# A change to a kernel

A Trainium2 kernel in raw Bass. Each change is traced through the code before it is run; then its result is given, and at the end why.

## The inputs

From the reference program:

~~~python
D_MODEL = 1024
BATCH = 1
SEQ = 512
DEPTH = 2
GRID_W = 64
CTX_LEN = 256
HEAD_DIM = 64
N_HEADS_A = 8
N_KV_A = 2
N_HEADS_B = 8
N_KV_B = 2
BRANCH_WIDTH = 512
CONV_K = 3
WINDOW = 128
Q_BLOCK = 128
N_BRANCH = 3
N_EXPERTS = 16
EXPERT_HIDDEN = 1024
CAPACITY_FACTOR = 2
ROPE_BASE = 10000.0
EPS = 1e-6
NEG_INF = -1e30
KV_A = N_KV_A * HEAD_DIM
KV_B = N_KV_B * HEAD_DIM
KV_END = 2 * KV_A + 2 * KV_B
OFF_QA = KV_END
OFF_QB = OFF_QA + N_HEADS_A * HEAD_DIM
OFF_CONV = OFF_QB + N_HEADS_B * HEAD_DIM
OFF_GATE = OFF_CONV + 3 * BRANCH_WIDTH
PROJ_WIDTH = OFF_GATE + N_BRANCH * D_MODEL
DEPTH_2 = 1
A_HEADS = D_MODEL // (2 * HEAD_DIM)
A_KV_HEADS = max(1, A_HEADS // 4)
A_WINDOW = 128
B_HEADS = D_MODEL // (2 * HEAD_DIM)
B_PATTERNS = ((128, 1), (512, 4), (2048, 16))
BLOCK = 128
ROPE_THETA = 10000.0
NEG = -1e30
A_WIDTH = A_HEADS * HEAD_DIM
A_KV_WIDTH = A_KV_HEADS * HEAD_DIM
B_WIDTH = B_HEADS * HEAD_DIM
MIX_WIDTH = A_WIDTH + B_WIDTH
IN_WIDTH = sum(IN_SPLITS)
def setup_inputs(seed=0):
    out = dict(first_inputs(seed))
    for name, value in second_inputs(seed + 1).items():
        if name != "x":
            out[name + "_2"] = value
    return out
def setup_inputs(seed=0):
    import zlib
    import numpy as np
    out = dict(_drawn_inputs(seed))
    spreads = {}
    factors = {'ctx': 3.119,
     'g_mix': 4.549,
     'g_ffn': 5.887,
     'qg_a': 8.0,
     'kg_a': 8.0,
     'qg_b': 8.0,
     'kg_b': 8.0,
     'sink_b': 8.0,
     'norm_gain_2': 2.706,
     'q_norm_a_2': 8.0,
     'k_norm_a_2': 8.0,
     'sinks_a_2': 8.0,
     'q_norm_b_2': 8.0,
     'k_norm_b_2': 8.0}
    for name, (base, spread) in spreads.items():
        noise = np.random.default_rng([zlib.crc32(name.encode()), seed]).standard_normal(out[name].shape)
        drawn = base * np.exp(spread * noise) if base else spread * noise
        out[name] = __import__('jax').numpy.asarray(drawn.astype(out[name].dtype))
    for name, factor in factors.items():
        out[name] = (out[name] * factor).astype(out[name].dtype)
    return out
~~~

## The kernel

This version passes the check below. Parts that the changes do not touch are left out, as marked.

~~~python
from contextlib import ExitStack
import numpy as np
import concourse.bass as bass
from concourse import mybir
F32 = mybir.dt.float32
ALU = mybir.AluOpType
ACT = mybir.ActivationFunctionType
AX = mybir.AxisListType
P = 128
D = 1024
KD = D // P
NX, NC = 512, 256
NT = NX + NC
DEPTH = 2
HD = 64
# ... lines 16 to 20 left out
CX, CC = 2 * NX // E, 2 * NC // E
SCALE = HD ** -0.5
NEG = -1e30
CH = 256
RING = 6
MORE = 13
KV_END, OFF_QA, OFF_QB, OFF_CONV, OFF_GATE = 512, 512, 1024, 1536, 3072
# ... lines 28 to 34 stand in the diff
PROWS = (80, 92)
M_DIL, M_BAND, M_PREV, M_NEXT = 0, 4 * P, 2 * P, 4 * P
def constants():
    c = np.zeros((P, C_END), np.float32)
    c[:, C_ID:C_ID + P] = np.eye(P)
    for w in range(2):
# ... lines 41 to 51 stand in the diff
        dist = P * b + q - k
        count = ((dist >= 0) & (dist <= 128)) * 1 + ((dist >= 0) & (dist % 4 == 0)) + ((dist >= 0) & (dist % 16 == 0))
        c[:, C_MASK2 + M_DIL + n * P:C_MASK2 + M_DIL + (n + 1) * P] = np.where(
            count > 0, np.log(np.maximum(count, 1)) / SCALE, NEG)
    c[:, C_MASK2 + M_BAND:C_MASK2 + M_BAND + P] = np.where(k > q, 0, NEG)
    c[:, C_MASK2 + M_BAND + P:C_MASK2 + M_BAND + 2 * P] = np.where(k <= q, 0, NEG)
    c[:, C_MASK + M_PREV:C_MASK + M_PREV + P] = np.where(k >= q, 0, NEG)
    c[:, C_MASK + M_NEXT:C_MASK + M_NEXT + P] = np.where(k <= q, 0, NEG)
    c[:, C_IOTA:C_IOTA + NX] = np.arange(NX)
    n4 = HD // 4
    inv = np.float32(10000.0) ** (-np.arange(n4, dtype=np.float32) / np.float32(n4))
    t = np.arange(NX)
    ang = np.concatenate([(t // 64).astype(np.float32)[:, None] * inv, (t % 64).astype(np.float32)[:, None] * inv], 1)
    n2 = HD // 2
    inv2 = np.float32(10000.0) ** (-np.arange(n2, dtype=np.float32) / np.float32(n2))
# ... lines 67 to 75 stand in the diff
        self.sem, self.at = sem, {k: n + 1 for n, k in enumerate(keys)}
        assert len(self.at) == len(keys)
def program(nc, x, c, ctx_in, c_ctx, w_ada, b_ada, g_mix, g_ffn, w_in, qg_a, kg_a, qg_b, kg_b, sink_b, conv_w,
            w_branch, w_out, w_router, w_e_gate, w_e_up, w_e_down, norm_gain_2, w_in_2, q_norm_a_2, k_norm_a_2,
            sinks_a_2, q_norm_b_2, k_norm_b_2, w_out_2, consts, out):
    with ExitStack() as stack:
        def sb(name, shape):
            return stack.enter_context(nc.sbuf_tensor(name, shape, F32))
        def sem(name):
            return stack.enter_context(nc.semaphore(name))
        ps = stack.enter_context(nc.psum_tensor("ps", [P, 8 * 512], F32))
        ring = sb("ring", [P, RING, 8 * CH])
        xT = sb("xT", [P, KD, NT])
        hT = sb("hT", [P, KD * NT])
        merged = sb("merged", [P, KD * NT])
        qbuf = sb("qbuf", [P, 4 * NT])
        obuf = sb("obuf", [P, 8 * NT])
        kbuf = sb("kbuf", [P, 2 * NT])
        vbuf = sb("vbuf", [P, 2560])
        con = sb("con", [P, C_HELD])
# ... lines 96 to 99 left out
        epsn = sb("epsn", [P, 2])
# ... lines 101 to 106 left out
        sqrs = sb("sq_rs", [P, 2 * NT])
        pr = sb("prob", [P, 4, NT])
# ... lines 109 to 125 left out
        half_rows = nc.dram_tensor("expert_sums_c", (2 * NC, D // 2), F32).ap()
        sums = {"x": nc.dram_tensor("expert_sums_x", (NX, D), F32).ap(), "c": half_rows.rearrange("(t h) f -> t (h f)", h=2)}
        clear = qbuf[:, 0:D]
        in_order = [nc.dram_tensor(f"expert_input_{w}", (D,), F32).ap() for w in ("shift", "scale")]
        apart = mod[:, 0, 0:2 * KD].rearrange("p (n k) -> p n k", n=2)
        sq, rs = sqrs[:, 0:NT], sqrs[:, NT:2 * NT]
# ... lines 132 to 140 stand in the diff
            "p (b k a) (g t) -> p b k a g t", b=2, k=2, g=2)
        mrow = [sq[:, n * CH:(n + 1) * CH] for n in (1, 2)]
        mrow2 = sq[:, CH:3 * CH].rearrange("p (w f) -> p w f", w=2)
        macc = [[vbuf[:, 0:D], vbuf[:, D:2 * D]],
                [kbuf[:, 0:D], pr[:].rearrange("p k t -> p (k t)")[:, 0:D]]]
        ADA_GROUPS = [(m, g) for m in range(DEPTH) for g in range(6) if (m, g) >= (0, 2)]
        rden_t = rs[:, 0:4 * P].rearrange("p (k t) -> p k t", k=4)
        turned = [b[:].rearrange("p (b k a g t) -> p b k a g t", b=2, k=6, a=2, g=2) for b in (merged, hT)]
        h3 = hT[:].rearrange("p (k t) -> p k t", k=KD)
        m3 = merged[:].rearrange("p (k t) -> p k t", k=KD)
        tok = merged[:].rearrange("p (t d) -> p t d", t=6)
        q3 = qbuf[:].rearrange("p (k t) -> p k t", k=4)
        o4 = obuf[:].rearrange("p (b k t) -> p b k t", b=2, k=4)
        k3 = kbuf[:].rearrange("p (k t) -> p k t", k=2)
# ... lines 155 to 158 left out
        q2a = qbuf[:, 0:4 * NX].rearrange("p (k t) -> p k t", k=4)
        q2b = merged[:, 8 * NX:12 * NX].rearrange("p (k t) -> p k t", k=4)
        sg2 = merged[:, 0:8 * NX].rearrange("p (k t) -> p k t", k=8)
        o2 = obuf[:, 0:8 * NX].rearrange("p (k t) -> p k t", k=8)
        k2b = obuf[:, 8 * NX:12 * NX].rearrange("p (k t) -> p k t", k=4)
        k2a = kbuf[:, 0:NX].rearrange("p (k t) -> p k t", k=1)
# ... lines 165 to 217 left out
        s_ident, s_const, s_param, s_x, s_rope2, s_router, s_out = (sem(n) for n in (
# ... lines 219 to 230 left out
        def units_first(l, br):
            units = []
            streams = [("x", i) for i in range(NX // P)] + ([("c", i) for i in range(NC // P)] if l == 0 else [])
            for st, i in streams:
                q0, mask = (i * P if st == "x" else NX + i * P), None
                if st == "c":
                    segs, lo, hi, tiles = [(0, NC, NX)], 0, NC, [4, 5]
                elif br == 0:
                    segs, lo, hi, tiles = [(0, NX, 0), (NX, NC, NX)], 0, NT, list(range(6))
                elif i == 0:
                    segs, lo, hi, tiles, mask = [(512, 2 * P, 0), (768, NC, NX)], 512, 1024, [0, 1, 4, 5], 3 * P
                else:
                    n = min(3, NX // P + 1 - i)
                    segs, lo, hi, mask = [(256, NC, NX), (512, n * P, (i - 1) * P)], 256, 512 + n * P, 0
                    tiles = [4, 5] + [i - 1 + m for m in range(n)]
# ... lines 246 to 261 left out
        UNITS = {l: units_first(l, 0) + units_first(l, 1) for l in range(DEPTH)}
# ... lines 263 to 266 left out
        def side_steps(l):
            steps, late = [], []
# ... lines 269 to 273 left out
            for m in range(4):
                for w in ("conv_c", "conv_x"):
                    for a in range(2 - l):
                        steps += [late + [("side", l, w, m, a, 0)]] + [[("side", l, w, m, a, q)] for q in range(1, (4, 2)[a])]
# ... lines 278 to 283 stand in the diff
            order, side = [], side_steps(l)
            for s in range(n + 2 + behind):
                p = s - behind
                banks = (len(units[p]["tiles"]) + 1) // 2 if 0 <= p < n else 0
                if s < n:
                    order.append(("S", l, s))
                if p % 4 == 3 and 3 <= p < n:
                    order.append(("Q", l, p // 4))
                if banks:
                    order.append(("T", l, p, 0))
                if side:
                    order += side.pop(0)
                if s < n:
                    order.append(("E", l, s))
                    if s % 4 == 3 and (l, units[s]["br"]) in SINK:
                        order.append(("K", l, s // 4))
                if banks > 1:
                    order.append(("T", l, p, 1))
                if p % 4 == 0 and p >= 4:
                    order.append(("R", l, p // 4 - 1))
                if p >= 2:
                    h, part = (p - 2) // 2, p % 2
                    if h < n // 2:
                        order.append(("V", l, h, part))
                        if part and h % 2:
                            order.append(("O", l, h // 2))
                if banks > 2:
                    order.append(("T", l, p, 2))
# ... lines 312 to 332 stand in the diff
                return jobs
            def long(j):
                return {"hsum": 0, "wsum": 0, "gate2": 2}.get(j[0], 1)
            assert not any(j[0] in SHORT for j in jobs)
            groups = [(m, g) for m in range(DEPTH) for g in range(6) if (m, g) >= (0, 2)]
            todo = [("acc",) + group + (q,) for group in groups for q in range(4)]
            count, passed, share = len(todo), 0, sum(map(long, jobs)) - 4
            order, due = [], []
            for j in jobs:
                order.append(j)
                passed += long(j)
                while due and due[0][0] <= passed:
                    order.append(due.pop(0)[1])
                while todo and (count - len(todo)) * share < passed * count:
                    k = todo.pop(0)
                    order.append(k)
                    if k[3] == 3:
                        due += [(passed + 2, ("rsum",) + k[1:3]), (passed + 3, ("adag",) + k[1:3])]
            assert not todo
            return order + [k for _, k in due]
        def tail_first():
# ... lines 354 to 363 left out
            jobs = [("rb", 0), x_job(0), ("rr", 0), c_job(0), x_job(1), x_logits(0), c_job(1), x_job(2), x_logits(1), c_logits(0)]
# ... lines 365 to 372 left out
        def tail_second():
            jobs = [("rb", 1), ("wout", 1, 0, "x"), ("rr", 1)]
# ... lines 375 to 378 left out
            return jobs + [("rep", 1, "x"), ("chosen", 1, "x")]
        def plan_layer(l):
            first = [("qk", l, "ka"), ("qk", l, "kb")] + [("qk", l, f"{w}{j}") for w in ("qa", "qb") for j in range(4)]
            if l == 1:
                first = first[2:4] + first[0:2] + first[4:]
            first += [("v", l, 0), ("v", l, 1)]
# ... lines 385 to 387 left out
            dense = conv + [(w, l, br, d) for br in (2, 0, 1) if br not in in_pairs for d in range(KD) for w in ("gate", "branch")]
            if pairs:
                dense[3:3] = [("wsum",) + pairs[0]]
                dense[2:2] = [("hsum", l)]
            for at, p in enumerate(pairs):
                dense += [("gate2",) + p] + [("wsum",) + q for q in pairs[at + 1:at + 2]]
                dense += [("branch", l, p[1], 2 * p[2] + m) for m in range(2)]
# ... lines 395 to 401 stand in the diff
            first += [("qk", 2, f"kb{j}") for j in range(4)] + [("qk", 2, f"qb{j}") for j in range(4)]
            first += [("v", 2, 1), ("v", 2, 2)] + [("silg", 2, d) for d in range(4)]
            return pipelined(2, first) + attention_order(2) + [("wt", 2, m, t) for m in range(4) for t in range(NX // P)]
        SEVEN = ("p1", "p6", "p5", "p7", "p2", "p4", "p3")
        PLAN = {0: plan_layer(0), 1: plan_layer(1), 2: plan_second()}
        PH = [(0, "mix"), (1, "mix"), (2, "mix")]
# ... lines 408 to 410 left out
        every = FIRST + [j for n in range(3) for j in PLAN[n]]
        def of(*kinds):
            return [j for j in every if j[0] in kinds]
        def event(name, keys):
            return Count(sem(name), keys)
        sq_ready = event("square_ready", [("n", 0, "mix", d) for d in range(KD)] + of("lg") + [("n", 2, "mix", d) for d in range(KD)])
# ... lines 417 to 419 left out
        xw_ready = event("mixed_in", of("wout"))
        rw_ready, diag_ready = event("router_scaled", of("rb")), event("router_bias_diag", of("rb"))
# ... lines 422 to 425 left out
        h_parts = [ph + (d, a) for ph in PH if ph[1] == "mix" for a in ((0, 512) if ph[0] < 2 else (0,)) for d in range(KD)]
        hpre = event("h_scaled", h_parts)
        h_ready = event("h_ready", h_parts)
        amp_ready = event("amplitude_ready", [(0, 0), (2, 0), (0, 1), (1, 0), (1, 1)])
        raw_scaled = event("raw_scaled", RAW)
        xT_ready, first_added = event("x_turned", list(range(1, KD, 2))), sem("first_squares_added")
        hs_of = {n: [j for j in PLAN[n] if j[0] == "hs"] for n in range(3)}
        rms_ready = event("root_ready", [("norm", 0, "mix")] + hs_of[0] + [("ss", 0, "x"), ("ss", 0, "c"), ("norm", 1, "mix", 0), ("norm", 1, "mix", NX)]
# ... lines 434 to 441 stand in the diff
        oc_ready = event("conv_ready", of("conv_b"))
        s_ready = event("scores_copied", [j + (a,) for j in of("S") for a in range(2)])
        p_ready = event("exp_ready", [j + (a,) for j in of("E") for a in range(2)])
        sd_ready = event("sink_shifted", of("K"))
        sx_ready = event("sink_exp_ready", of("K"))
        rc_ready = event("row_sum_inverted", of("Q"))
        bank_jobs = [of("T", "R")[r::2] for r in range(2)]
# ... lines 449 to 451 left out
        pv_done = event("values_summed", of("V"))
        oT_ready = event("outT_ready", of("O"))
        PAIR_FIRST = {l: next((j[1:] for j in PLAN[l] if j[0] == "gate2"), None) for l in range(DEPTH)}
        before_pair = {}
        for l in range(DEPTH):
            dense_jobs = [j for j in PLAN[l] if j[0] in ("gate2", "branch")]
            last = [None, None]
# ... lines 459 to 487 left out
        ROUNDS = E // QUAD
        job = {}
        used, parts = [0] * 5, [0] * 5
# ... lines 491 to 646 left out
        def paired(w, lo, jj):
            hs = [2 * jj, 4 + 2 * jj, 2 * jj + 1, 5 + 2 * jj]
# ... lines 649 to 751 left out
        for n, jobs in enumerate((FIRST + PLAN[0], PLAN[1], PLAN[2])):
# ... lines 753 to 764 left out
        def load_params(eng, l):
# ... lines 766 to 777 left out
            for n, g in enumerate((qg_a, kg_a, qg_b, kg_b)):
                for r in range(2):
                    param(prob[PQK + n:PQK + n + 1, l, r * HD:(r + 1) * HD], g[l:l + 1, :])
            param(sinks[:, l, :], sink_b[l].partition_broadcast(P))
            if l == 1:
                rows(PEXTRA, norm_gain_2[0])
                for n, g in enumerate((q_norm_a_2, k_norm_a_2, q_norm_b_2, k_norm_b_2)):
                    for r in range(2):
                        param(prob[PEXTRA + 8 + n:PEXTRA + 9 + n, 1, r * HD:(r + 1) * HD], g)
                param(sinks[:, 2, :], sinks_a_2[0].partition_broadcast(P))
# ... lines 788 to 799 stand in the diff
        def attn_bufs(l, br):
            if l < 2:
# ... lines 802 to 809 stand in the diff
                return pr_second[:, 2 * (p % 3) + a, 0:u["hi"] - u["lo"]]
            return pr[:, 2 * (p % 2) + a, 0:u["hi"] - u["lo"]]
        def stats(tile, t, u, a):
# ... lines 813 to 818 left out
        def turned_to(j):
            l, p, b = j[1:]
            n = min(2, len(UNITS[l][p]["tiles"]) - 2 * b)
            to = exps_of(l, p)[:, p // 2 % 2, 2 * b:2 * b + n, :, p % 2, :]
            at = TBANK[bank_of[j]]
            return to, ps[:, at:at + n * 256].rearrange("p (k a t) -> p k a t", k=n, a=2)
# ... lines 825 to 833 left out
        def _(pe):
# ... lines 835 to 849 left out
            def begin(key, slot=None):
                if slot is None:
                    slot, turn[0] = turn[0], (turn[0] + 1) % 3
                if slot == 2 and in_banks[0]:
                    for r in range(2):
                        pe.wait_ge(tb_done[r].sem, bank_at[r])
                    in_banks[0] = False
                n = used[slot]
                used[slot] += 1
                job[key] = [slot, n, None]
                if n:
                    pe.wait_ge(free[slot], n)
                return BANK[slot]
            def part(mm, key):
                slot = job[key][0]
                parts[slot] += 1
                mm.then_inc(full[slot], 1)
                job[key][2] = parts[slot]
# ... lines 868 to 881 left out
            def need(ev, key):
                pe.wait_ge(ev.sem, ev.at[key])
# ... lines 884 to 939 left out
            def run(j):
# ... lines 941 to 981 left out
                elif kind in ("qk", "conv_b", "gate", "silg", "branch", "wout"):
# ... lines 983 to 986 left out
                    if kind == "branch":
# ... lines 988 to 992 left out
                        product(j, None, w, q3 if br == 2 else o4[:, br], wd, 4)
                    elif kind == "wout":
# ... lines 995 to 997 left out
                        b = begin(j)
# ... lines 999 to 1001 left out
                    else:
                        product(j, (l, "mix"), w, h3, wd, KD)
                    chunk_end[cn] = (full[job[j][0]], job[j][2])
                elif kind == "v":
                    ck, m = chunk_of(j)
                    cn, slot = weights(ck)
                    n, nt = (P, 6) if l < 2 else (P, 4) if j[2] == 0 else (CH, 4)
                    b = begin(j)
                    for t in range(nt):
                        for k in range(KD):
                            mm = pe.matmul(ps[:, b + t * n:b + (t + 1) * n], h3[:, k, t * P:(t + 1) * P],
                                           ring3(slot)[:, k, m * P:m * P + n], start=k == 0, stop=k == KD - 1)
                    part(mm, j)
                    chunk_end[cn] = (full[job[j][0]], job[j][2])
                elif kind == "adf":
                    g, q = j[2:]
                    if q == 0:
                        pe.wait_ge(sil_ready, 1)
                        begin(j[:3], HEAD_SUMS)
                    b = BANK[HEAD_SUMS]
                    cn, slot = weights(j)
                    for k in range(2):
                        for r in range(4):
                            mm = pe.matmul(ps[32 * r:32 * (r + 1), b:b + CH], silc[:, 2 * q + k, :],
                                           ring3(slot, 2)[:, k, r * CH:(r + 1) * CH],
                                           start=q == 0 and k == 0, stop=q == 3 and k == 1, tile_position=(0, 32 * r))
# ... lines 1028 to 1113 left out
                elif kind == "affT":
                    t0, t1 = TILES_OF[j[2]]
                    b = begin(j, 0 if j[2] == "c" else None)
# ... lines 1117 to 1123 left out
                elif kind == "chosen":
                    need(picked, j[1:])
                    b = begin(j)
                    mm = spread_ranks(b, j[2])
                    part(mm, j)
# ... lines 1129 to 1145 stand in the diff
                    if first_of_branch(l, j[2]):
                        need(q_ready, last_rot(l, u["br"]))
                    b = [begin(j + (a,), a) for a in range(2)]
                    for n, (c0, w, k0) in enumerate(u["segs"]):
                        for a in range(2):
                            r = slice(a * HD, (a + 1) * HD)
# ... lines 1152 to 1160 left out
                    for n, m in enumerate(range(2 * j[3], min(2 * j[3] + 2, len(u["tiles"])))):
# ... lines 1162 to 1171 left out
                elif kind == "V":
                    h, late = j[2:]
# ... lines 1174 to 1179 left out
                    if not late:
                        for r in range(2):
                            last = [t for t in bank_jobs[r] if t[0] == "T" and t[1] == l and t[2] // 2 == h]
# ... lines 1183 to 1188 left out
                    tiles, own = u["tiles"], (l, u["br"]) == (2, 1)
                    steps = [(g, m, a) for g in (range(2) if own else (None,)) for m in range(len(tiles)) for a in range(2)]
                    cut = len(steps) // 4 * 2 or 1
                    for g, m, a in steps[cut:] if late else steps[:cut]:
                        r = slice(a * HD, (a + 1) * HD)
                        if own:
                            out_, exp_, col = ps[r, b + g * P:b + (g + 1) * P], exps[:, m, a, g, :], UNITS[l][2 * h + g]["vcols"][a]
                        else:
                            out_, exp_, col = ps[r, b:b + 2 * P], exps[:, m, a].rearrange("p g t -> p (g t)"), u["vcols"][a]
                        mm = pe.matmul(out_, v(tiles[m], col), exp_, start=m == 0, stop=m == len(tiles) - 1,
                                       tile_position=(0, a * HD))
# ... lines 1200 to 1343 left out
            def experts_second():
# ... lines 1345 to 1399 left out
                for step in PAIR_STEPS:
# ... lines 1401 to 1418 left out
                    for j in range(2):
                        for h in range(2):
                            for e in range(2):
                                s0 = pair * P + e * CX
                                to = ps[e * CX:(e + 1) * CX, b + h * 512:b + (h + 1) * 512]
                                if own[e] == IN_XT:
                                    to = to.rearrange("p (h f) -> p h f", h=2)
# ... lines 1426 to 1432 left out
            pe.wait_ge(s_ident, 16)
# ... lines 1434 to 1454 left out
        def _(sp):
            def load(n):
                slot = chunk_at[n][0]
                if chunk_prev[n] is not None:
                    done, value = chunk_end[chunk_prev[n]]
                    sp.wait_ge(done, value)
                if RING <= n - LOOPC[0] < RING + len(FIRST_PLACES):
                    done, value = chunk_end[LOOPC[0] - 1]
                    sp.wait_ge(done, value)
                    if slot == RING:
                        sp.wait_ge(rows_written[0, "x"], 64)
                        sp.wait_ge(rows_written[0, "c"], 32)
                elif second_first.get(slot) != n:
                    pass
                elif slot == IN_XT:
                    sp.wait_ge(hpre.sem, hpre.at[1, "mix", KD - 1, NX])
                elif slot == IN_KQ or slot == GAPS:
                    sp.wait_ge(acc_ready.sem, acc_ready.at[1, "x"])
                elif slot == MIDDLE - 1:
                    sp.wait_ge(xw_ready.sem, xw_ready.at["wout", 1, KD - 1, "x"])
                elif slot == MIDDLE:
                    sp.wait_ge(rows_written[1, "x"], 64)
                elif MIDDLE < slot <= SCRATCH:
                    sp.wait_ge(chosen_ready.sem, chosen_ready.at[1, "x"])
                    sp.wait_ge(rows_landed[1, "x"], 32)
                elif slot >= RING:
                    sp.wait_ge(gate_used.sem, gate_used.at["branch", 1, 1, KD - 1])
                for at, src in chunks[n]:
# ... lines 1483 to 1489 left out
                    sp.dma_start(dst, src).then_inc(w_full[slot], 16)
            def write_rows(l, st, a, e):
                for t in range(a, e):
# ... lines 1493 to 1504 stand in the diff
            write_rows(0, "x", 0, 2)
            load(LOOPC[0] + 3)
            write_rows(0, "x", 2, 4)
# ... lines 1508 to 1513 left out
            later = ONCE_AT.index(23)
# ... lines 1515 to 1523 left out
            for j in of("wt"):
                m, t = j[2:]
                sp.wait_ge(out_added.sem, out_added.at[j])
                sp.dma_start(out[0, t * P:(t + 1) * P, m * CH:(m + 1) * CH], xtok[t][:, m, :]).then_inc(s_out, 16)
            sp.wait_ge(s_out, 16 * len(of("wt")))
        @block.gpsimd
        def _(pool):
# ... lines 1531 to 1535 left out
            def fetch_rows(l, i, groups):
                for g in groups:
                    m = 2 * i + g if g < 2 else 8 + i
                    pool.indirect_dma_start(gathered[l][g], None, rows[l, "xxc"[g]],
                                            bass.IndirectOffsetOnAxis(idx[:, m:m + 1], 0)).then_inc(rows_landed[l, "xxc"[g]], 16)
# ... lines 1541 to 1555 left out
            def bring_back():
                for t in range(NT // P):
                    st, r = ("x", t * P) if t < NX // P else ("c", t * P - NX)
                    pool.dma_start(back[t], sums[st][r:r + P, :]).then_inc(s_back, 16)
# ... lines 1560 to 1563 left out
            pool.wait_ge(q_ready.sem, q_ready.at["rot", 0, "ka"])
            for t in range(NT // P):
                st, r = ("x", t * P) if t < NX // P else ("c", t * P - NX)
                pool.dma_start(sums[st][r:r + P, :], clear).then_inc(s_zeroed, 16)
            for l in range(DEPTH):
                if l == 1:
# ... lines 1570 to 1578 left out
                    pool.dma_start(con[:, C_COS:C_HELD], consts[:, C_COS2:C_END]).then_inc(s_rope2, 16)
                    pool.dma_start(con[:, C_MASK:C_MASK + 6 * P], consts[:, C_MASK2:C_COS2]).then_inc(s_rope2, 16)
# ... lines 1581 to 1601 left out
        class Engine:
            def __init__(self, eng, step_sem):
                self.eng, self.step, self.n, self.phases = eng, step_sem, 0, 0
            def do(self, ins, ev=None, key=None):
                if ev is None:
                    self.n += 1
                    ins.then_inc(self.step, 1)
                    self.eng.wait_ge(self.step, self.n)
                else:
                    ins.then_inc(ev.sem, 1)
                    self.eng.wait_ge(ev.sem, ev.at[key])
            def need(self, ev, key):
                self.eng.wait_ge(ev.sem, ev.at[key])
            def read(self, key):
                slot, _, value = job[key]
                self.eng.wait_ge(full[slot], value)
                return BANK[slot]
            def release(self, key):
                self.eng.sem_inc(free[job[key][0]], 1)
# ... lines 1621 to 1625 left out
        def _(act):
            A = Engine(act, act_step)
            sc = nc.scalar
            def func(o, i, f, **kw):
                return sc.activation(o, i, f, **kw)
# ... lines 1631 to 1643 left out
            def root(to, key, w, n):
                b = A.read(key)
                A.do(func(to[:, 0:w], ps[:, b:b + w], ACT.Sqrt, bias=epsn[:, n == D:(n == D) + 1]), rms_ready, key)
                A.release(key)
# ... lines 1648 to 1672 left out
            def run(j):
                kind, l = j[0], j[1]
                if kind == "adf" and j[3] == 3:
                    b = A.read(j[:3])
                    A.do(sc.copy(mrow[j[2]], ps[:, b:b + CH]), ada_copied, j)
                    A.release(j[:3])
                elif kind == "ns":
                    root(rs, ("norm", 0, "mix"), NT, D)
                elif kind == "nc":
                    key = ("norm", 1, "mix", NX)
                    b = A.read(key)
                    A.do(func(rs[:, NX:NT], ps[:, b:b + NC], ACT.Sqrt, bias=epsn[:, 1:2]), rms_ready, key)
                    A.release(key)
                    norm((1, "mix"), NT, [(NX, NT)])
                elif kind == "rsum":
                    b = A.read(j)
                    A.read(group_turned[-1] if group_turned else FIRST[-2])
                    A.do(sc.copy(mrow2, ps[:, b:b + 2 * CH].rearrange("p (w f) -> p w f", w=2)), ada_copied, j)
                    A.release(j)
# ... lines 1692 to 1713 stand in the diff
                        A.do(sc.copy(v4[:, j[2]], ps[:, b:b + NT].rearrange("p (t f) -> p t f", f=P)), v_ready, j)
                    else:
                        n, f0 = (P, 0) if j[2] == 0 else (CH, P + CH * (j[2] - 1))
                        A.do(sc.copy(v2[:, :, f0:f0 + n], ps[:, b:b + 4 * n].rearrange("p (t f) -> p t f", f=n)), v_ready, j)
                    A.release(j)
                elif kind == "conv_c":
# ... lines 1720 to 1725 left out
                    A.release(j)
# ... lines 1727 to 1734 left out
                elif kind == "ss":
# ... lines 1736 to 1741 left out
                    sums = ps[:, b:b + 2 * (t1 - t0)].rearrange("p (t z) -> p t z", z=2)[:, :, 0]
# ... lines 1743 to 1811 left out
            def experts_first():
                def taken(p):
# ... lines 1814 to 1824 left out
                    elif kind == "inc":
                        for h in range(2):
                            d = 2 * n + h
                            ins = func(xs3[:, d, 2 * P:3 * P], ps[:, b + h * P:b + (h + 1) * P], ACT.Identity,
                                       bias=mod3[:, 0, SH2 + d, 1:2], scale=amp4[:, 0, 1, d, 1:2])
# ... lines 1830 to 1839 left out
                def squares(h, sides):
                    last = ROUNDS - 1
# ... lines 1842 to 1952 left out
        def _(dve):
# ... lines 1954 to 2006 left out
            def modulation_group(j):
                l, g = j[1:]
                b = V.read(j)
                bias = pv[:, l, PB_ADA + 8 * g:PB_ADA + 8 * (g + 1)].rearrange("p (r h) -> p r h", h=2)
# ... lines 2011 to 2023 left out
            def modulation_first(j):
                g = j[2]
                b = V.read(j)
                for h in range(2):
                    bias = pv[:, 0, PB_ADA + 8 * g + h:PB_ADA + 8 * (g + 1):2].unsqueeze(2).broadcast_to([P, 4, 2])
                    ins = v.tensor_tensor(mod3[:, 0, 8 * g + h:8 * (g + 1):2, :],
                                          ps[:, b + 8 * h:b + 8 * (h + 1)].rearrange("p (r w) -> p r w", w=2), bias, ALU.add)
# ... lines 2031 to 2034 left out
                V.release(j)
# ... lines 2036 to 2038 left out
                    V.do(v.tensor_scalar(amp4[:, 0, 0], amp4[:, 0, 0], D ** 0.5, None, ALU.mult), amp_ready, (0, 0))
            def scaled(ph, a, e, d0, d1):
                for d in range(d0, d1):
# ... lines 2042 to 2048 stand in the diff
                elif kind == "nc":
                    V.need(rms_ready, ("norm", 1, "mix", NX))
                    V.do(v.reciprocal(rs[:, NX:NT], rs[:, NX:NT]))
                    scaled((1, "mix"), NX, NT, 0, KD)
# ... lines 2053 to 2056 left out
                elif kind == "adft" and j[2] == 1:
                    modulation_first(j)
                    scaled((0, "mix"), 0, NX, 0, 2)
                elif kind == "adft":
                    modulation_first(j)
                    scaled((0, "mix"), 0, NX, 2, KD)
                    V.do(v.reciprocal(rs[:, NX:NT], rs[:, NX:NT]))
                    scaled((0, "mix"), NX, NT, 0, KD)
                elif kind == "pv":
# ... lines 2066 to 2068 left out
                    V.do(v.tensor_scalar(pv[:, 1, PEXTRA + 8:PEXTRA + 12], pv[:, 1, PEXTRA + 8:PEXTRA + 12], HD ** 0.5, None, ALU.mult))
                    V.do(v.tensor_scalar(nsink[:, :, :], sinks[:, :, :], -1.0, None, ALU.mult))
                    V.do(v.tensor_scalar(amp4[:, 2, 0, :, 0], pv[:, 1, PEXTRA:PEXTRA + KD], D ** 0.5, None, ALU.mult), amp_ready, (2, 0))
                elif kind == "qk":
                    b = V.read(j)
                    if j in RAW:
                        V.do(v.tensor_tensor(qk_dest(*j[1:])[:, 0:w], ps[:, b:b + w], rsn, ALU.mult), raw_scaled, j)
                    else:
                        V.need(qsq_ready, j)
                        V.do(v.tensor_copy(qk_dest(*j[1:])[:, 0:w], ps[:, b:b + w]))
                    V.release(j)
                    if j == RAW[0]:
                        for d in range(KD):
# ... lines 2082 to 2098 stand in the diff
                    m, half = j[2:]
                    a, e = ((0, 512), (512, NT))[half]
                    u, y = conv_u, q3[:, m]
                    tap = [pv[:, l, PCONV + 4 * t + m:PCONV + 4 * t + m + 1] for t in range(3)]
# ... lines 2103 to 2107 left out
                    V.release(j)
# ... lines 2109 to 2290 left out
                elif kind == "O":
# ... lines 2292 to 2294 left out
                    sums = ps[:, b:b + 512].rearrange("p (k t) -> p k t", k=4)
# ... lines 2296 to 2368 left out
            def experts_first():
# ... lines 2370 to 2408 left out
                last = ROUNDS - 1
# ... lines 2410 to 2437 left out
                    V.do(v.tensor_tensor(h3[:, d, 0:NX], xT[:, d, 0:NX], ps[:, b:b + NX], ALU.mult), hpre, (1, "mix", d, 0))
# ... lines 2439 to 2506 left out
~~~

## The check

Each version is built for the chip and then run in the instruction-level simulator with its race detector on. The run must end, and the outputs must be finite and agree with the reference within bounds. A version can fail by a data race, a semaphore race, a deadlock, NaN or inf, wrong values, a read of memory that it has not written, or a refusal by the build. The simulator fills memory that was never written with NaN and refuses most reads of bytes that still belong to an earlier tile.

## Change 1, to the kernel above

~~~diff
--- before.py
+++ after.py
@@ -28,7 +28,7 @@
 Q2A, K2A, G2A, Q2B, K2B, V2B, G2B, W2 = 0, 512, 768, 1280, 1792, 2304, 2816, 3328
 PB_ADA, PG_MIX, PG_FFN, PCONV, PQK, PEXTRA = 0, 48, 56, 64, 76, 80
 SH1, SC1, GT1, SH2, SC2, GT2 = (8 * j for j in range(6))
-C_ID, C_PICK, C_ROT, C_HEAD, C_MASK, C_IOTA = 0, 128, 136, 264, 392, 392 + 7 * P
+C_ID, C_PICK, C_HEAD, C_MASK, C_IOTA = 0, 128, 136, 264, 264 + 7 * P
 C_COS = C_IOTA + NX
 C_SIN, C_HELD = C_COS + NX, C_COS + 2 * NX
 C_MASK2, C_COS2, C_SIN2, C_END = C_HELD, C_HELD + 6 * P, C_HELD + 6 * P + NX, C_HELD + 6 * P + 2 * NX
@@ -41,11 +41,7 @@
         for r in range(4):
             c[32 * r + w, C_PICK + 2 * r + w] = 1.0
     for f in range(P):
-        h, r = f // HD * HD, f % HD
-        if r < HD // 2:
-            c[h + r + HD // 2, C_ROT + f] = -1.0
-        else:
-            c[h + r - HD // 2, C_ROT + f] = 1.0
+        h = f // HD * HD
         c[h:h + HD, C_HEAD + f] = 1.0
     q, k = np.arange(P)[:, None], np.arange(P)[None, :]
     for n, b in enumerate((2, 2, 1, 0)):
@@ -67,9 +63,9 @@
     ang2 = t.astype(np.float32)[:, None] * inv2
     for f in range(P):
         c[f, C_COS:C_COS + NX] = np.cos(ang[:, f % n2])
-        c[f, C_SIN:C_SIN + NX] = np.sin(ang[:, f % n2])
+        c[f, C_SIN:C_SIN + NX] = np.sin(ang[:, f % n2]) * (-1 if f % HD < n2 else 1)
         c[f, C_COS2:C_COS2 + NX] = np.cos(ang2[:, f % n2])
-        c[f, C_SIN2:C_SIN2 + NX] = np.sin(ang2[:, f % n2])
+        c[f, C_SIN2:C_SIN2 + NX] = np.sin(ang2[:, f % n2]) * (-1 if f % HD < n2 else 1)
     return c
 class Count:
     def __init__(self, sem, keys):
@@ -132,9 +128,11 @@
         ident = con[:, C_ID:C_ID + P]
         prob, probT = pr[:, 0:2, :], pr[:, 2:4, :]
         cond = pr[0:2 * KD, 2, 0:P]
-        roots = [rs, pr[:, 1, :]]
-        squares = [sq, pr[:, 2, :]]
-        turn_term = pr[:, 0, 0:NX]
+        roots = [rs, sq]
+        squares = [pr[:, r, :] for r in range(4)]
+        by_tile = merged[:].rearrange("p (r t) -> p r t", t=NT)
+        inverse_roots = [by_tile[:, 0:4, :]] * 2 + [obuf[:, 0:4 * NX].rearrange("p (r t) -> p r t", t=NX)]
+        turn_terms = [by_tile[:, 4:8, 0:NX]] * 2 + [obuf[:, 4 * NX:8 * NX].rearrange("p (r t) -> p r t", t=NX)]
         rsn = pr[:, 3, 0:NX]
         conv_u = vbuf[:, 2 * D - NX:2 * D + NC]
         turned_band = hT[:].rearrange("p (k t) -> p k t", k=KD)[:, :, NX:NT].rearrange(
@@ -278,6 +276,8 @@
                         steps[-1].append((w, l, m, a))
                         late = [("conv_taps", l, m, a)] if w == "conv_x" else []
             return steps + [late]
+        def last_rot(l, br):
+            return ("rot", l, "qb3" if br else "qa3")
         def attention_order(l):
             units = UNITS[l]
             n, behind = len(units), TURN_BEHIND[l]
@@ -312,21 +312,31 @@
             assert not side
             return order
         def pipelined(l, jobs):
-            order, sums, rots = [], [], []
+            tiles = [j[1:] for j in jobs if j[0] == "qk"]
+            order, waiting, made = [], [], 0
             for j in jobs:
                 order.append(j)
-                while len(rots) > (0 if j[0] == "v" and l < 2 else 1):
-                    order.append(rots.pop(0))
-                if sums:
-                    t = sums.pop(0)
-                    order.append(("hs",) + t)
-                    rots.append(("rot",) + t)
-                if j[0] == "qk":
-                    sums.append(j[1:])
-            order += rots
-            for t in sums:
-                order += [("hs",) + t, ("rot",) + t]
-            return order
+                for stages in waiting:
+                    order += stages.pop(0)
+                waiting = [stages for stages in waiting if stages]
+                if j[0] != "qk":
+                    continue
+                made += 1
+                if made % 4 == 0 or made == len(tiles):
+                    n = (made - 1) // 4
+                    quad = tiles[4 * n:made]
+                    sums = [("hs", l, n), ("spread", l, n)]
+                    normed = [("nrm",) + t for t in quad] + [("swap", l, n)]
+                    rots = [("rot",) + t for t in quad]
+                    if made == len(tiles) and l < 2:
+                        for stages in waiting:
+                            order += sum(stages, [])
+                        waiting = [[sums + normed]]
+                        late = rots
+                    else:
+                        waiting.append([sums, normed, rots])
+            assert not waiting
+            return order + late if l < 2 else order
         SHORT = ("rb", "rr", "lg")
         def with_modulation(l, jobs):
             if l > 0:
@@ -395,7 +405,11 @@
             first = pipelined(l, first)
             if l == 1:
                 first.insert(1, ("nc", l))
-            return first + attention_order(l) + with_modulation(l, dense) + (tail_first, tail_second)[l]()
+            attention, first, last = attention_order(l), first[:-2], first[-2:]
+            assert last[1] == last_rot(l, 1)
+            at = attention.index(("S", l, 1)) + 1
+            attention[at:at] = last
+            return first + attention + with_modulation(l, dense) + (tail_first, tail_second)[l]()
         RAW = (("qk", 2, "ka"), ("qk", 2, "qa0"), ("qk", 2, "qa1"))
         def plan_second():
             first = list(RAW) + [("v", 2, 0)] + [("qk", 2, f"qa{j}") for j in range(2, 4)]
@@ -434,8 +448,32 @@
                           + hs_of[1] + [("ss", 1, "x"), ("norm", 2, "mix")] + hs_of[2])
         hs_number = {j: n for m in range(3) for n, j in enumerate(hs_of[m])}
         qsq_ready = event("head_square_ready", of("qk"))
-        qn_ready = event("head_normed", of("hs"))
+        inverted = event("head_roots_inverted", of("hs"))
+        qn_ready = event("head_normed", of("nrm"))
         q_ready = event("head_rotated", of("rot"))
+        s_spread = sem("head_roots_spread")
+        s_swapped = sem("head_halves_swapped")
+        quads, quad_of, place_of = {}, {}, {}
+        for n in range(3):
+            tiles = [j[1:] for j in PLAN[n] if j[0] == "qk"]
+            for at, t in enumerate(tiles):
+                quad_of[t], place_of[t] = ("hs", n, at // 4), at % 4
+                quads.setdefault(("hs", n, at // 4), []).append(t)
+        def kinds(quad):
+            out = []
+            for r, t in enumerate(quads[quad]):
+                if out and t[1][:-1] == quads[quad][r - 1][1][:-1] and t[1][-1].isdigit():
+                    out[-1][1] = r + 1
+                else:
+                    out.append([r, r + 1])
+            return out
+        swap_at, spread_at, before_quad = {}, {}, {}
+        swaps, spreads, quad_before = 0, 0, None
+        for j in of("hs"):
+            before_quad[j], quad_before = quad_before, j
+            swaps += len(kinds(j)) * P // (HD // 2) * 16
+            spreads += len(quads[j]) * 2 * 16
+            swap_at[j], spread_at[j] = swaps, spreads
         v_ready = event("values_ready", of("v"))
         cg_ready = event("conv_gate_copied", of("conv_c"))
         cu_used = event("conv_input_used", of("conv_taps"))
@@ -788,12 +826,23 @@
         block = stack.enter_context(nc.Block())
         def width(l, name):
             return NT if l == 0 or (l == 1 and name in ("ka", "kb")) else NX
+        def summed(quad):
+            wide = [r for r, t in enumerate(quads[quad]) if width(*t) == NT]
+            return [(slice(0, 32 * len(quads[quad])), 0, NX)] + ([(slice(32 * wide[0], 32 * (wide[-1] + 1)), NX, NT)] if wide else [])
         def halves(w):
             return [(0, 512)] + ([(512, w)] if w > 512 else [])
         def qk_dest(l, name):
             if l < 2:
                 return {"ka": k3[:, 0, :], "kb": k3[:, 1, :]}.get(name) if name[0] == "k" else o4[:, "ab".index(name[1]), int(name[2]), :]
             return {"ka": k2a, "qa": q2a, "kb": k2b, "qb": q2b}[name[:2]][:, int(name[2:] or 0), :]
+        def tiles_from(l, name, n):
+            m = int(name[2:] or 0)
+            if l < 2:
+                group = k3 if name[0] == "k" else o4[:, "ab".index(name[1])]
+                m = "ab".index(name[1]) if name[0] == "k" else m
+            else:
+                group = {"ka": k2a, "qa": q2a, "kb": k2b, "qb": q2b}[name[:2]]
+            return group[:, m:m + n, 0:NX]
         def gain_col(l, name):
             n = ("qa", "ka", "qb", "kb").index(name[:2])
             return pv[:, l, PQK + n:PQK + n + 1] if l < 2 else pv[:, 1, PEXTRA + 8 + n:PEXTRA + 9 + n]
@@ -802,8 +851,6 @@
                 return o4[:, br], k3, lambda t, c0: v4[:, br, t, c0:c0 + HD]
             return (q2a, q2b)[br], (k2a, k2b)[br], lambda t, c0: v2[:, t, c0:c0 + HD]
         PARAM_DMAS = (3 + 1 + 8 + 1, 3 + 1 + 8 + 1 + 1 + 8 + 1)
-        def last_rot(l, br):
-            return ("rot", l, "qb3" if br else "qa3")
         pr_second = pr[:].rearrange("p k t -> p (k t)").rearrange("p (k t) -> p k t", t=NX)
         def scored(l, p, a, u):
             if l == 2:
@@ -1129,17 +1176,16 @@
                 elif kind == "hs":
                     if j == hs_of[0][0]:
                         pe.wait_ge(s_const, 16)
-                    need(qsq_ready, ("qk",) + j[1:])
+                    need(qsq_ready, ("qk",) + quads[j][-1])
                     b = begin(j, HEAD_SUMS)
-                    for a, e in halves(width(*j[1:])):
-                        mm = pe.matmul(ps[:, b + a:b + e], con[:, C_HEAD:C_HEAD + P], squares[hs_number[j] % 2][:, a:e],
-                                       start=True, stop=True)
+                    for a, e in halves(NT):
+                        for r, t in enumerate(quads[j]):
+                            if width(*t) >= e:
+                                mm = pe.matmul(ps[32 * r:32 * (r + 1), b + a:b + e], con[:, C_HEAD + HD - 16:C_HEAD + HD + 16],
+                                               squares[r][:, a:e], start=True, stop=True, tile_position=(0, 32 * r))
                     part(mm, j)
-                elif kind == "rot":
-                    need(qn_ready, ("hs",) + j[1:])
-                    b = begin(j)
-                    part(pe.matmul(ps[:, b:b + NX], con[:, C_ROT:C_ROT + P], qk_dest(*j[1:])[:, 0:NX],
-                                   start=True, stop=True), j)
+                elif kind in ("spread", "nrm", "swap", "rot"):
+                    pass
                 elif kind == "S":
                     u = UNITS[l][j[2]]
                     q, k, _ = attn_bufs(l, u["br"])
@@ -1493,12 +1539,12 @@
                     r = (t - TILES_OF[st][0]) * P
                     sp.wait_ge(tok_ready.sem, tok_ready.at["tok", l, t])
                     sp.dma_start(rows[l, st][r:r + P, :], token_rows[l][:, t, :]).then_inc(rows_written[l, st], 16)
-            sp.dma_start(con[:, 0:C_ROT], consts[:, 0:C_ROT]).then_inc(s_ident, 16)
+            sp.dma_start(con[:, 0:C_HEAD], consts[:, 0:C_HEAD]).then_inc(s_ident, 16)
             sp.dma_start(tok[:, 0:4, :], x[0].rearrange("(t p) d -> p t d", p=P)).then_inc(s_x, 16)
             sp.dma_start(tok[:, 4:6, :], ctx_in[0].rearrange("(t p) d -> p t d", p=P)).then_inc(s_x, 16)
             for n in range(RING + 4):
                 load(n)
-            sp.dma_start(con[:, C_ROT:C_HELD], consts[:, C_ROT:C_HELD]).then_inc(s_const, 16)
+            sp.dma_start(con[:, C_HEAD:C_HELD], consts[:, C_HEAD:C_HELD]).then_inc(s_const, 16)
             end = RING + 4
             for n in range(end, LOOPC[0] + 3):
                 load(n)
@@ -1692,22 +1738,47 @@
                     group_turned.append(("adag",) + j[1:])
                 elif kind == "qk":
                     w = width(l, j[2])
-                    n = hs_number[("hs",) + j[1:]]
+                    n = hs_number[quad_of[j[1:]]]
                     b = A.read(j)
-                    if n >= 2:
-                        A.read(hs_of[l][n - 2])
+                    if n >= 1:
+                        A.read(hs_of[l][n - 1])
                     elif l > 0:
                         A.read(("affT", l - 1, "x"))
                     if j in RAW:
                         A.need(raw_scaled, j)
-                    A.do(func(squares[n % 2][:, 0:w], qk_dest(*j[1:])[:, 0:w] if j in RAW else ps[:, b:b + w], ACT.Square), qsq_ready, j)
+                    A.do(func(squares[place_of[j[1:]]][:, 0:w], qk_dest(*j[1:])[:, 0:w] if j in RAW else ps[:, b:b + w], ACT.Square), qsq_ready, j)
+                elif kind == "swap":
+                    quad = ("hs",) + j[1:]
+                    A.need(qn_ready, ("nrm",) + quads[quad][-1])
+                    if before_quad[quad]:
+                        A.need(q_ready, ("rot",) + quads[before_quad[quad]][-1])
+                    for a, e in kinds(quad):
+                        tiles = tiles_from(*quads[quad][a], e - a)
+                        for r in range(0, P, HD // 2):
+                            to, at = slice(r, r + HD // 2), r + HD // 2 if r % HD == 0 else r - HD // 2
+                            act.dma_start(turn_terms[l][to, a:e, :], tiles[at:at + HD // 2]).then_inc(s_swapped, 16)
+                elif kind == "spread":
+                    quad = ("hs",) + j[1:]
+                    A.need(inverted, quad)
+                    col = NT if hs_number[quad] % 2 == 0 else 0
+                    for r, t in enumerate(quads[quad]):
+                        w = width(*t)
+                        for h in range(2):
+                            root_row = bass.AP(sqrs, (32 * r + 16 * h) * 2 * NT + col, [[2 * NT, 1], [0, HD], [1, w]])
+                            act.dma_start(inverse_roots[l][h * HD:(h + 1) * HD, r, 0:w], root_row).then_inc(s_spread, 16)
                 elif kind == "hs":
                     n = hs_number[j]
-                    if n >= 2:
-                        A.need(qn_ready, hs_of[l][n - 2])
-                    elif n == 0:
+                    if n == 0:
                         A.need(*last_rs[0])
-                    root(roots[n % 2], j, width(*j[1:]), HD)
+                    b = A.read(j)
+                    parts = summed(j)
+                    for r, a, e in parts:
+                        ins = func(roots[n % 2][r, a:e], ps[r, b + a:b + e], ACT.Sqrt, bias=epsn[r, 0:1])
+                        if a == parts[-1][1]:
+                            A.do(ins, rms_ready, j)
+                        else:
+                            A.do(ins)
+                    A.release(j)
                 elif kind == "v":
                     b = A.read(j)
                     if l < 2:
@@ -2042,7 +2113,7 @@
                     V.do(v.tensor_tensor(h3[:, d, a:e], xT[:, d, a:e], rs[:, a:e], ALU.mult), hpre, ph + (d, a))
             def run(j):
                 kind, l = j[0], j[1]
-                w = width(l, j[2] if kind in ("qk", "hs") else "")
+                w = width(l, j[2] if kind in ("qk", "nrm") else "")
                 if kind == "ns":
                     V.need(rms_ready, ("norm", 0, "mix"))
                     V.do(v.reciprocal(rs[:, 0:NX], rs[:, 0:NX]))
@@ -2082,17 +2153,25 @@
                             V.do(v.tensor_tensor(h3[:, d, 0:NX], m3[:, d, 0:NX], rsn, ALU.mult), h_ready, (2, "mix", d, 0))
                 elif kind == "hs":
                     V.need(rms_ready, j)
-                    root = roots[hs_number[j] % 2]
-                    V.do(v.reciprocal(root[:, 0:w], root[:, 0:w]))
+                    root, parts = roots[hs_number[j] % 2], summed(j)
+                    for r, a, e in parts:
+                        ins = v.reciprocal(root[r, a:e], root[r, a:e])
+                        if a == parts[-1][1]:
+                            V.do(ins, inverted, j)
+                        else:
+                            V.do(ins)
+                elif kind == "nrm":
+                    dve.wait_ge(s_spread, spread_at[quad_of[j[1:]]])
                     t = qk_dest(*j[1:])[:, 0:w]
-                    V.do(v.scalar_tensor_tensor(t, t, gain_col(*j[1:]), root[:, 0:w], ALU.mult, ALU.mult), qn_ready, j)
+                    V.do(v.scalar_tensor_tensor(t, t, gain_col(*j[1:]), inverse_roots[l][:, place_of[j[1:]], 0:w], ALU.mult, ALU.mult),
+                         qn_ready, j)
                 elif kind == "rot":
                     t = qk_dest(*j[1:])[:, 0:NX]
+                    turn_term = turn_terms[l][:, place_of[j[1:]], :]
                     if j[1:] == (0, "ka"):
                         dve.wait_ge(s_const, 16)
-                    b = V.read(j)
-                    V.do(v.tensor_tensor(turn_term, ps[:, b:b + NX], con[:, C_SIN:C_SIN + NX], ALU.mult))
-                    V.release(j)
+                    dve.wait_ge(s_swapped, swap_at[quad_of[j[1:]]])
+                    V.do(v.tensor_tensor(turn_term, turn_term, con[:, C_SIN:C_SIN + NX], ALU.mult))
                     V.do(v.tensor_tensor(t, t, con[:, C_COS:C_COS + NX], ALU.mult))
                     V.do(v.tensor_tensor(t, t, turn_term, ALU.add), q_ready, j)
                 elif kind == "conv_x":
~~~

### Trace

1. Hunks in order.
- Constants: `C_ROT` removed, C_HEAD 264→136, C_MASK 264, and `C_SIN`/`C_SIN2` signed.
- Views: `roots = [rs, sq]`; squares are four rows of `pr`; `inverse_roots` and `turn_terms` lie in `merged` (layers 0, 1) or `obuf` (layer 2).
- `last_rot` moves up.
- `pipelined` works in quads: hs, spread, nrm, swap, rot. The last two rots go behind `("S", l, 1)`.
- Events: `inverted`, re-keyed `qn_ready`, `s_spread`, `s_swapped`, and the count tables.
- Helpers `summed` and `tiles_from`.
- PE: hs in 32-column tiles; the rot matmul is gone.
- SP: constant load bounds.
- ACT: squares, swap and spread DMAs, hs roots.
- DVE: hs, nrm, rot.

2. Constants. The loads `con[:, 0:C_HEAD]` and `con[:, C_HEAD:C_HELD]` cover everything. The old matrix gave -x[f+32] for f%64<32 and +x[f-32] otherwise. The swap copies r=0 from 32, r=32 from 0, r=64 from 96 and r=96 from 64, and the sine carries -1 for f%64<32. The product is the same.

3. Job lists, layer 0. Tiles ka kb qa0 qa1 | qa2 qa3 qb0 qb1 | qb2 qb3. After qa1 the stages wait; qa2 pops hs0+spread, qa3 pops nrm+swap, qb0 pops the rots. Quad 1: qb2 pops its sums, qb3 its nrm+swap, then its rots are flushed. Quad 2: v0 pops hs, spread, nrm, swap, and `late` holds rot qb2, qb3. `first[-2:]` matches the assertion. Layer 2 has 13 tiles, quads 4,4,4,1; v jobs and silg empty `waiting`, so the final assertion holds.

4. Do PE and ACT lock? Tile 4 is ahead of hs0. Its ACT square waits on `A.read(hs_of[l][0])`; PE issues qk tile 4, then hs0, whose need is the square of tile 3, already earlier on ACT. For the later hs jobs HEAD_SUMS is freed by the earlier ACT hs. No cycle appears there.

5. PE hs. Stationary columns C_HEAD+48..+79 give 16 columns of head 0 and 16 of head 1. Output partitions are 32r..32r+31, tile (0,32r). Each quadrant and bank gets one start=True matmul, and the Trainium skill (PSUM) states that bits are cleared per bank × quadrant, so the tiles do not disturb each other. Head h is read at partition 32r+16h, which agrees with `root_row`. One increment on the last matmul suffices, because the TensorE page says matmuls complete in program order.

6. Partial rows. Layer 1 quad 0 is qa0 qa1 ka kb, so wide=[2,3] and the second part is partitions 64:128, columns 512:768. PE writes exactly r=2,3 there. Layer 0's last quad is 0:64 for both parts. Neither the root nor the reciprocal reads an unwritten row. The spread width follows `width(*t)`.

7. Root reuse. `A.need(qn_ready, hs_of[l][n - 2])` is gone. Can hs2 overwrite `rs` while spread 0 reads it? ACT's own swap 0 needs `qn_ready` of quad 0's last nrm, and that nrm waited for the full `s_spread`. Swap 0 is ahead of hs2 on ACT. `col` is NT for even n (rs) and 0 for odd n (sq), matching the roots.

8. Shared DMA semaphores. Spread 0 adds 8*16=128. Spread 1 needs `inverted` of quad 1, which DVE reaches only after nrm of quad 0 waited for 128. Swap 0 has kinds [0,1],[1,2],[2,4], 3*4*16=192; swap 1 needs the last rot of quad 0, past its 192 wait. In layer 2 normed(2) stands before sums(3), and rots(2) before swap 3. Increments of different quads never mix in one wait.

9. Squares in `pr`. Quad n's squares wait for hs n-1 on PE, so old rows have been read. Layer 2 place 3 is qa2 and overwrites `rsn`. Its readers are the RAW scalings and h3. ACT squared qa1 after `raw_scaled` of qa1, and DVE scales h3 right after ka, before that. The overwrite follows every printed reader. Before the layer 0 list, `prob` feeds layer 0's pv and modulation, on which h and hence the first qk depend; the full lifetime lines are left out.

10. Inverse roots in `merged` against turned exponentials. Half 0 (columns 0:3072) equals `by_tile` 0:4; half 1 equals 4:8. By `p // 2 % 2`, units 0,1 use half 0 and units 2,3 half 1. Does T of unit 0 overwrite before nrm qb3 has read? T needs E0, E0 needs the scores of S0, copied after the nrms in the job order. Does T of unit 2 overwrite before rot qb3? Its scores S2 come after the inserted rots on DVE. Both orders hold if the score copies are DVE's, which the mask addition implies; those lines are left out.

11. Swap against rot. Rot multiplies the tile by cosine in place; it first waits for `swap_at` of the whole quad, so every DMA read has landed. The next swap into `turn_terms` needs the previous quad's last rot. S of branch 0 needs rot qa3 only; the first S of branch 1 needs qb3, queued on DVE after S1, so nothing circles.

12. Layer 2 in `obuf`. Inverse roots take 0:2048, turn terms 2048:4096, k2b 4096:6144. `o2` covers 0:4096 but is written by O, after all rots on DVE. Whether a weight chunk still lives in `obuf` then is in left-out lines.

13. Operand forms. The root source is [[1536,1],[0,64],[1,w]] against a [64,w] destination; its first dim has count 1 and later steps stay in the partition. The DMA page allows a repeating source. The Trainium skill does not say whether the extra unit dim is accepted by the builder. Swap shapes are [32,n,512] both sides, with partitions in dim 0. Activation and reciprocal slices start at 0 or 64.

14. Weighing. Printed orderings close each new access. The riskiest is the spread write and its nrm read in `merged` next to the attention's T copies, closed by the half split together with the E→S chain on DVE. What remains is lifetimes of `obuf` and `pr` in unseen lines and the shape of the root source. The forecast is a pass.

Verdict before the run: it passes the check (chance of passing: 77 in 100).

### Result

The version failed with a data race.

~~~text
RaceCondition: Single-core race (core 0)
READ(hT) without proper synchronization with prior op WRITE(hT) which is DVE instruction #1364, but this READ is only synchronized with DVE instructions through #1363.
Prior Instruction I-18680 : DVE TensorTensor out=[dt.float32@hT_set:[[6144, 128], [1, 512]]] in=[dt.float32@merged_set:[[6144, 128], [1, 512]], dt.float32@prob_set+2304:[[3072, 128], [1, 512]]] op=AluOpType.mult  update:S[h_ready]++1
Current Instruction I-9127 :  PE Matmult wait:S[psum_free0]>=149 out=[dt.float32@ps_set:[[4096, 128], [1, 128]]] in=[dt.float32@ring_set+4224:[[12288, 128], [1, 128]], dt.float32@hT_set:[[6144, 128], [1, 128]]] start_tensor_calc=True stop_tensor_calc=False tile_size=(128, 128) tile_position=(0, 0) 
~~~

## Trying a fix

DVE #1364 writes `h3` for d=0 in layer 2; PE reads those columns. Ring offset 4224 is slot 2 plus 128, and 128 output columns fit `("v", 2, 0)`. PE is synchronized only through DVE #1363: likely by the release of RAW `ka`, which stands just before the `h3` loop. The `v` branch never waits on `h_ready`. The old `pipelined` put hs of qa0 before that job; its square needs `raw_scaled` of qa0, later than all eight `h3` writes. The quads move hs 0 behind qa3, losing this order. The repair must make `v` wait for the last `h3` write. Moving hs forward would break the quad. In layers 0 and 1 `v` follows every `qk`; later layer 2 readers follow this wait on PE.

~~~diff
--- before.py
+++ after.py
@@ -1054,4 +1054,6 @@
                     cn, slot = weights(ck)
                     n, nt = (P, 6) if l < 2 else (P, 4) if j[2] == 0 else (CH, 4)
+                    if l == 2:
+                        need(h_ready, (l, "mix", KD - 1, 0))
                     b = begin(j)
                     for t in range(nt):
~~~

The key `(2, "mix", KD - 1, 0)` is the last entry of `h_parts`, so its count covers all eight writes. DVE makes them right after RAW `ka`, whose matmuls PE issued earlier, so the wait closes no cycle. No count changes. The remaining risk is a second fault in layer 2, which the race hid: the lifetimes of `obuf` under `inverse_roots` and `turn_terms` rest partly on left-out lines. A pass is likelier than not. Chance of passing: 80 in 100.

The patched version passed the check.

The run confirms that waiting for the last `h3` write before the `v` matmuls removes the race and that no second fault shows in this check; the patched version was not run on a chip. The patch cures the fault. Its repeats for the two later `v` jobs add nothing. It also orders the early `k` matmuls behind later scalings, whose output they do not read; a wait per `k` in the `t == 0` pass would be enough.

## Why change 1 failed

A matmul has to be ordered after the write that makes its operand, for example by a wait on that write's event or by a chain of waits that passes through it; the wait for its output slot orders the other engine's work only up to the release. Before the change, a chain through an earlier hs job, ACT's square and DVE's scaling protected `v`. The rule comes from the message; the Trainium skill's architecture page states that engines run in parallel and unsynced access is a real hazard, so a chip could read stale `hT`.

The trace in hindsight. Step 3 went wrong by omission. It ran the layer 0 list by hand, but for layer 2 gave only the sizes of the quads and "v jobs and silg empty `waiting`". It checked that the stages drain and did not ask which PE waits the moved hs jobs had carried. Step 4 compared qk and hs order for deadlock alone. Step 9 even placed the `h3` scaling "right after ka", yet used that only for the reuse of `rsn` and never asked who reads `h3` next.

The body of `weights`, which the "v" branch calls, is left out; that it orders no `h3` write before these matmuls is borne out by the message. Step 14's "Printed orderings close each new access" overlooked an old access whose protection had moved.

To carry over. When a change delays or regroups jobs on a queue, list the semaphore waits each moved job carried and check every job now issued ahead of it for a read or a write ordered only through them.
